# A change to a kernel

A Trainium2 kernel in raw Bass. Each change is traced through the code before it is run; then its result is given, and at the end why.

## The inputs

From the reference program:

~~~python
D_MODEL = 1024
BATCH = 1
SEQ = 512
DEPTH = 1
CHUNK = 64
N_PREV_CHUNKS = 8
BAND_CHUNKS = N_PREV_CHUNKS + 1
N_HEADS = 16
HEAD_DIM = 64
D_ATTN = N_HEADS * HEAD_DIM
D_CONV = D_MODEL
CONV_WIDTH = 3
MAX_REL = 256
D_FF = 4 * D_MODEL
N_BRANCHES = 2
EPS = 1e-6
NEG_INF = -1e30
DEPTH_2 = 2
F32 = jnp.float32
N_MIXERS = 4
GRID_W = 64
MEM_LEN = 256
NORM_EPS = 1e-6
ATT_HEADS = 16
ATT_KV_HEADS = 4
ATT_HEAD_DIM = D_MODEL // ATT_HEADS
ATT_Q_W = ATT_HEADS * ATT_HEAD_DIM
ATT_KV_W = ATT_KV_HEADS * ATT_HEAD_DIM
ROPE_THETA = 10000.0
WINDOW = 128
ATT_BLOCK = 128
NA_ROWS_MAX = 8
NA_COLS = 16
NA_QCOLS = 16
NA_KCOLS = NA_QCOLS + NA_COLS
X_HEADS = 4
X_HEAD_DIM = 128
X_W = X_HEADS * X_HEAD_DIM
HG_KEY_DIM = 128
HG_HEADS = D_MODEL // HG_KEY_DIM
HG_VAL_DIM = D_MODEL // HG_HEADS
HG_W = HG_HEADS * HG_KEY_DIM
HG_CHUNK = 16
SSM_INNER = 2 * D_MODEL
SSM_HEAD_DIM = 64
SSM_HEADS = SSM_INNER // SSM_HEAD_DIM
SSM_GROUPS = 8
SSM_HEADS_PER_GROUP = SSM_HEADS // SSM_GROUPS
def setup_inputs(seed=0):
    out = dict(first_inputs(seed))
    for name, value in second_inputs(seed + 1).items():
        if name != "x":
            out[name + "_2"] = value
    return out
def setup_inputs(seed=0):
    import zlib
    import numpy as np
    out = dict(_drawn_inputs(seed))
    spreads = {}
    factors = {'q_norm_g': 8.0,
     'k_norm_g': 8.0,
     'conv_b': 4.901,
     'b_gate': 8.0,
     'mem_norm_g_2': 4.602,
     'a_sink_2': 8.0,
     'b_lb_logits_2': 60.632,
     'ffn_conv_b_2': 4.283,
     'b_norm_g_2': 8.0}
    for name, (base, spread) in spreads.items():
        noise = np.random.default_rng([zlib.crc32(name.encode()), seed]).standard_normal(out[name].shape)
        drawn = base * np.exp(spread * noise) if base else spread * noise
        out[name] = jnp.asarray(drawn.astype(out[name].dtype))
    for name, factor in factors.items():
        out[name] = (out[name] * factor).astype(out[name].dtype)
    return out
~~~

## The kernel

This version passes the check below. Parts that the changes do not touch are left out, as marked.

~~~python
from contextlib import ExitStack, contextmanager
import numpy as np
import concourse.bass as bass
from concourse import mybir
F32 = mybir.dt.float32
F32R = mybir.dt.float32r
ALU = mybir.AluOpType
ACT = mybir.ActivationFunctionType
P = 128
T = 512
D = 1024
DT = D // P
BLOCKS = T // P
EPS = 1e-6
NEG = -1e30
RING = 4
SLOT_TILES = 8
BANKS = 4
HEADS, HEAD_DIM, CHUNK, MAX_REL = 16, 64, 64, 256
# ... lines 20 to 22 left out
MEM = 256
KV_HEADS = 4
X_HEADS = 4
FF2 = 2816 // P
HG_HEADS, HG_CHUNK = 8, 16
CHUNKS = T // HG_CHUNK
BLOCK_CHUNKS = P // HG_CHUNK
LEAD = {"qkv", "up0", "memkv", "a_in", "a_out", "ffn_in0", "b_in", "b_out", "ffn_in1"}
# ... lines 31 to 38 stand in the diff
_at = 0
for _name, _n in [
# ... lines 41 to 61 left out
class Stage:
    def __init__(self, name, cbs, kt, first_slot, first_cb, prev):
        self.name, self.cbs, self.kt = name, cbs, kt
        self.first_slot, self.first_cb, self.prev = first_slot, first_cb, prev
        self.slots = cbs * kt // SLOT_TILES
        self.lead = name in LEAD
        self.free = None
# ... lines 69 to 74 left out
    def bank(self, c):
        return (self.first_cb + c) % BANKS
class Order:
    def __init__(self, eng, own):
        self.eng, self.own, self.count, self.last = eng, own, {}, None
        self.it = self.lo = None
        self.per, self.base = {}, {}
    def wait(self):
        if self.last is not None:
            self.eng.wait_ge(*self.last)
    def __call__(self, ins, sem=None):
        sem = self.own if sem is None else sem
        ins.then_inc(sem, 1)
        self.count[sem] = self.count.get(sem, 0) + 1
        if self.it is None:
            self.last = (sem, self.count[sem])
        else:
            per = self.per[sem]
            self.last = (sem, self.it * per + (self.count[sem] - self.lo * per))
# ... lines 94 to 97 left out
        self.last = None
        before = dict(self.count)
# ... lines 100 to 112 left out
def column(buf, i):
    if isinstance(i, int):
        return buf[:, i:i + 1]
# ... lines 116 to 121 stand in the diff
        self.v, self.out_part, self.out_cols, self.last, self.dst = v, out_part, out_cols, last, dst
        self.heads_bias = heads_bias
def build(nc, stream, x_in, mem_in, consts_in, rope_in, params_in, masks_in, ext_in, out):
    stages = {}
    slot = cb = 0
    prev = None
    for name, cbs, kt in STAGES:
# ... lines 129 to 134 left out
    with ExitStack() as ctx:
        def sem(name):
            return ctx.enter_context(nc.semaphore(name))
        KB = 1024
        base = (nc.sbuf_base + 63) // 64 * 64
        def sb(name, shape, offset, dtype=F32):
            return nc.alloc_sbuf_tensor_at(name, [P] + list(shape), dtype, offset=base + offset)
# ... lines 142 to 145 left out
        h_hi = sb("h_hi", [DT, T], 64 * KB, F32R)
        h_lo = sb("h_lo", [DT, T], 80 * KB, F32R)
# ... lines 148 to 153 left out
        small = {}
# ... lines 155 to 165 left out
        rstd_in = sb("rstd_in", [T], at)
# ... lines 167 to 169 left out
        def ar(name, shape, kb, dtype=F32):
            return sb(name, shape, arena + int(kb * KB), dtype)
# ... lines 172 to 174 left out
        normed = ar("normed", [2, T], 76)
# ... lines 176 to 180 left out
        v_feat = ar("v_feat", [2, T], 64)
        toeplitz = ar("toeplitz", [2, T], 80)
        probs = ar("probs", [4, T], 84)
        probs_t = ar("probs_t", [2, T], 92)
# ... lines 185 to 191 left out
        mem = ar("mem", [DT, MEM], 80)
        mem_k = [ar(f"mem_k{i}", [X_HEADS, MEM], 80 + 8 * i) for i in range(2)]
        mem_v = [ar(f"mem_v{i}", [MEM // P, X_HEADS * P], 84 + 8 * i) for i in range(2)]
# ... lines 195 to 200 stand in the diff
        xq = ar("xq", [X_HEADS, T], 48)
        probs2 = ar("probs2", [4, T], 56)
        probs2_t = ar("probs2_t", [2, T], 64)
# ... lines 204 to 208 left out
        hg_in = [ar(f"hg_in{i}", [5, T], 24 + 10 * i) for i in range(2)]
# ... lines 210 to 218 left out
        rstd_head = ar("rstd_head", [T], 88)
# ... lines 220 to 223 left out
        def const(name, n=P):
            c = CONST_COLS[name]
            return consts[:, c:c + n]
        def param(name, i=0):
            c = PARAM_COLS[name]
            if isinstance(i, int):
                return params[:, c + i:c + i + 1]
            return params[:, bass.ds(i + c, 1)]
        acc = [ctx.enter_context(nc.psum_tensor(f"acc{i}", [P, T], F32)) for i in range(BANKS)]
        ps_s = [ctx.enter_context(nc.psum_tensor(f"ps_s{i}", [P, T], F32)) for i in range(2)]
        ps_t = ctx.enter_context(nc.psum_tensor("ps_t", [P, T], F32))
        ps_o = ctx.enter_context(nc.psum_tensor("ps_o", [P, T], F32))
        small_in = sem("small_in")
        mem_loaded = sem("mem_loaded")
        loaded = [sem(f"loaded{i}") for i in range(RING)]
        bias_in = [sem(f"bias_in{i}") for i in range(2)]
        hi_made = sem("hi_made")
        split_made = sem("split_made")
        slot_done = sem("slot_done")
        for s in stages.values():
            s.free = sem(f"free_{s.name}")
# ... lines 245 to 247 left out
        h_ready = sem("h_ready")
        o_ready = sem("o_ready")
# ... lines 250 to 259 left out
        v_ready = sem("v_ready")
# ... lines 261 to 294 left out
        units1, units_win, units_x = [], [], [[], []]
        for h in range(HEADS):
            off = HEAD_DIM * (h % 2)
            for t in range(BLOCKS):
                units1.append(Unit(
# ... lines 300 to 302 left out
                    out_part=off, out_cols=(t * P, (t + 1) * P), last=h % 2 == 1 and t == BLOCKS - 1,
                    dst=o_all[:, h // 2, :], heads_bias=(h, t == 0)))
            kv = 2 * (h // 8) + h % 2
            for t in range(BLOCKS):
                lo, hi = max(0, t - 1), min(BLOCKS, t + 2)
                m = CONST_COLS["win_mask"] + (lo - t + 1) * P
                units_win.append(Unit(
# ... lines 310 to 312 left out
                    out_part=off, out_cols=(t * P, (t + 1) * P), last=h % 2 == 1 and t == BLOCKS - 1,
                    dst=o2[:, h // 2, :]))
        for layer in range(2):
            for h in range(X_HEADS):
                for t in range(BLOCKS):
# ... lines 318 to 324 stand in the diff
            sp.dma_start(params[:], params_in).then_inc(small_in, 16)
            sp.dma_start(consts[:], consts_in).then_inc(small_in, 16)
# ... lines 327 to 331 left out
            with sp.Fori(1, n_slots // RING, 1) as it:
                for s in range(RING):
                    sp.wait_ge(split_made, it * RING + (s + 1 - RING))
# ... lines 335 to 340 left out
        def _(pool):
            def split(it, s):
                pool.wait_ge(loaded[s], it * 16 + 16)
                if not isinstance(it, int):
                    pool.wait_ge(slot_done, it * RING + (s + 1 - RING))
                raw = w_raw[:, s, :]
                hi = w_hi[:, s, :, :].rearrange("p t n -> p (t n)")
                lo = w_lo[:, s, :, :].rearrange("p t n -> p (t n)")
                nc.gpsimd.tensor_tensor(hi, raw, small["zero"][:].to_broadcast([P, D]), ALU.add).then_inc(hi_made, 1)
                pool.wait_ge(hi_made, it * RING + (s + 2))
                nc.gpsimd.tensor_tensor(lo, raw, f32(hi), ALU.subtract).then_inc(split_made, 1)
            nc.gpsimd.memset(small["zero"][:], 0.0).then_inc(hi_made, 1)
# ... lines 353 to 366 left out
        def _(pe):
# ... lines 368 to 373 left out
            def three_passes(st, ps, s, t, x_hi, x_lo, k, cols):
                hi, lo = w_hi[:, s, t, :], w_lo[:, s, t, :]
                nc.tensor.matmul(ps, hi, x_hi[:, k, 0:cols], start=(k == 0), stop=False)
                nc.tensor.matmul(ps, hi, x_lo[:, k, 0:cols], start=False, stop=False)
                mm = nc.tensor.matmul(ps, lo, x_hi[:, k, 0:cols], start=False, stop=(k == st.kt - 1))
                if t == SLOT_TILES - 1:
                    mm.then_inc(slot_done, 1)
            def bank_free(st, c):
                if isinstance(c, int) and c < BANKS:
                    if st.prev is not None:
                        pe.wait_ge(st.prev.free, st.prev.cbs - BANKS + c + 1)
                else:
                    pe.wait_ge(st.free, c - (BANKS - 1))
            def products(st, it, body, j, x_hi, x_lo, cols=T, ready=None):
                bank_free(st, it * body + j)
                for k in range(st.kt):
                    tile = j * st.kt + k
                    if tile % SLOT_TILES == 0:
                        pe.wait_ge(split_made, it * (body * st.kt // SLOT_TILES) + (st.first_slot + tile // SLOT_TILES + 1))
                    if ready is not None:
# ... lines 394 to 410 stand in the diff
                products(st, 0, st.cbs, c, x_hi, x_lo, cols, ready)
            def looped(st, body, x_hi, x_lo, ready=None, then=None):
                if st.lead:
                    lead(st, x_hi, x_lo, ready, then)
                else:
                    for j in range(body):
                        products(st, 0, body, j, x_hi, x_lo, T, ready if j == 0 else None)
                assert body % BANKS == 0 and body * st.kt // SLOT_TILES % RING == 0 and (body == BANKS or not st.lead)
                with pe.Fori(1, st.cbs // body, 1) as it:
                    for j in range(body):
                        products(st, it, body, j, x_hi, x_lo)
            def waits_for(sem_, first):
                return lambda k: pe.wait_ge(sem_, first + k + 1)
            def sum_square(i, tiles, ones, cols=T, sq=square):
                if i == 0:
                    n["rms"] += 1
                    take_t(rms_ready, n["rms"])
                pe.wait_ge(sq_ready, n["sq"] + 1)
# ... lines 429 to 439 stand in the diff
                pe.wait_ge(st.free, c + 1)
                for b in range(blocks):
                    mm = nc.tensor.transpose(ps_t[:, b * P:(b + 1) * P], src[:, b * P:(b + 1) * P], const("ident"))
                mm.then_inc(vt_done, 1)
            def rotate(st, i):
                take_t(rope_done, i + 1)
# ... lines 446 to 452 stand in the diff
                        return
                    u = units[i]
                    if u0 + i >= 2:
                        pe.wait_ge(s_used, u0 + i - 1)
                    nc.tensor.matmul(ps_s[(u0 + i) % 2][:, 0:u.width], u.q, u.k, start=True, stop=True).then_inc(s_ready, 1)
                def turn(i):
# ... lines 459 to 461 left out
                    src = p[:, (u0 + i) % 4, :]
# ... lines 463 to 465 left out
                def weigh(i):
# ... lines 467 to 476 left out
                    if u.last:
                        n["o"] += 1
# ... lines 479 to 493 stand in the diff
                block_at(st, c, h_hi, h_lo)
                for i in plan[c]:
                    sum_square(0, 1, const("pair_ones"))
                if c > 2 * DT:
                    transpose_v(st, c - 1, v_feat[:, (c - 1) % 2, :])
# ... lines 499 to 505 stand in the diff
            def proj(it):
                first = isinstance(it, int)
                for j in range(4):
                    if j % 2 == 0:
                        products(st, it, 4, j, o_hi1, o_lo1, ready=waits_for(o_ready, 0) if first and j == 0 else None)
                    else:
                        products(st, it, 4, j, y_hi, y_lo, ready=waits_for(y_ready, 0) if first and j == 1 else None)
            proj(0)
            with pe.Fori(1, st.cbs // 4, 1) as it:
                proj(it)
# ... lines 516 to 552 stand in the diff
                block_at(st, c, h_hi, h_lo)
                for i in plan[c]:
                    rotate(st, i)
                if 11 <= c <= 12:
# ... lines 557 to 575 stand in the diff
                def own(d, bank, at):
                    for b in range(BLOCKS):
# ... lines 578 to 580 left out
                def level(d, i, bank, at):
                    half = HG_CHUNK << i
# ... lines 583 to 614 left out
            def head_updates(h, d):
                bank = ps_s[1 - d]
                pe.wait_ge(v_ready, v0 + h + 1)
                pe.wait_ge(hg_s, 3 * h + 2 + d)
                pe.wait_ge(hg_ke, 2 * h + d + 1)
                for b in range(BLOCKS - 1):
                    src = b + d
# ... lines 622 to 624 left out
            def head_out(h):
                pe.wait_ge(hg_chain, h + 1)
                pe.wait_ge(o_taken, n["o"])
                for b in range(BLOCKS):
# ... lines 629 to 634 left out
                    for i, (left, right) in enumerate(parts):
                        mm = nc.tensor.matmul(ps_o[:, cols], left, right, start=(i == 0), stop=(i == len(parts) - 1))
# ... lines 637 to 644 stand in the diff
                    head_updates(h - 1, 1)
                head_in(h + 1, 1)
# ... lines 647 to 657 left out
                head_in(h + 1, 4)
# ... lines 659 to 667 stand in the diff
            n = {"sq": 0, "rms": 0, "unit": 0}
            def squared(src, cols=T, sq=square):
                bufs = sq.shape[1]
                if n["sq"] >= bufs:
                    act.wait_ge(sq_used, n["sq"] - bufs + 1)
                nc.scalar.activation(sq[:, n["sq"] % bufs, 0:cols], src, ACT.Square).then_inc(sq_ready, 1)
                n["sq"] += 1
            def root(sums, scale, eps, cols=T, dst=rms):
                act.wait_ge(sq_used, sums)
                if n["rms"]:
                    act.wait_ge(rms_used, n["rms"])
                nc.scalar.activation(dst[:, 0:cols], ps_t[:, 0:cols], ACT.Sqrt, scale=scale, bias=eps).then_inc(rms_ready, 1)
                n["rms"] += 1
            def norm(src, sem_, first, cols=T, sq=square):
                for i in range(DT):
# ... lines 683 to 689 stand in the diff
                        return
                    u, b = units[i], (u0 + i) % 4
                    act.wait_ge(s_used, u0 + i + 1)
                    nc.scalar.activation(p[:, b, 0:u.width], p[:, b, 0:u.width], ACT.Exp, scale=-1.0,
                                         bias=small["neg_max"][:, b:b + 1],
                                         accum_out=small["row_sum"][:, b:b + 1]).then_inc(p_ready, 1)
                    if u.sink is not None:
                        nc.scalar.activation(small["sink_exp"][:, b:b + 1], u.sink[0], ACT.Exp,
                                             bias=small["neg_max"][:, b:b + 1]).then_inc(sink_ready, 1)
                    if u.heads_bias is not None and i >= BLOCKS:
                        load_bias(i + BLOCKS)
                def take(i):
# ... lines 702 to 705 left out
                    nc.scalar.activation(p_t[:, b, 0:u.width], ps_t[:, 0:u.width], ACT.Copy).then_inc(pt_ready, 1)
                def load_bias(i):
# ... lines 708 to 710 left out
                    if h >= 2:
                        act.wait_ge(s_used, u0 + i - BLOCKS)
# ... lines 713 to 717 left out
                exps(1)
# ... lines 719 to 724 stand in the diff
            for i in range(DT):
                squared(x_res[:, i, :])
            root(DT, 1.0 / D, small["eps_d"][:])
            st = stages["qkv"]
            for c in range(2 * DT + 1):
                if c < 2 * DT:
                    act.wait_ge(st.free, c + 1)
                    squared(qk[:, c, :])
                if c:
# ... lines 734 to 764 stand in the diff
                if 0 <= h < HG_HEADS:
                    act.wait_ge(st.free, X_HEADS + 5 * h + j + 1)
                    t_ = hg_in[h % 2][:, j, :]
                    nc.scalar.activation(t_, t_, func).then_inc(done, 1)
            def head_in(h):
                for j in (2, 3):
                    head_act(h, j, ACT.Sigmoid, hg_sig)
                head_act(h, 0, ACT.Silu, hg_silu_q)
                head_act(h - 1, 4, ACT.Silu, hg_silu_g)
# ... lines 774 to 784 left out
            for h in range(HG_HEADS):
# ... lines 786 to 803 left out
                nc.scalar.activation(hg_v[:].rearrange("p b n -> p (b n)"), ps_t[:], ACT.Copy).then_inc(v_ready, 1)
# ... lines 805 to 816 left out
        def _(dve):
            step = Order(dve, dve_own)
            n = {"rms": 0, "v": 0, "unit": 0, "sink": 0, "vbuf": 0}
            def split(src, hi, lo, sem_, gain=None):
                step.wait()
                if gain is None:
                    step(nc.vector.tensor_copy(hi, src))
                    step.wait()
                    step(nc.vector.tensor_tensor(lo, src, f32(hi), ALU.subtract), sem_)
                else:
                    step(nc.vector.tensor_scalar(hi, src, gain, None, ALU.mult))
                    step.wait()
                    step(nc.vector.scalar_tensor_tensor(lo, src, gain, f32(hi), ALU.mult, ALU.subtract), sem_)
            def invert_rms(dst, src=rms, cols=T):
                n["rms"] += 1
# ... lines 832 to 839 stand in the diff
                for i in range(DT):
# ... lines 841 to 851 left out
            def scaled(st, c, dst, factor=None):
                cols = dst.shape[-1]
                dve.wait_ge(slot_done, st.made(c))
                step.wait()
                src, by = acc[st.bank(c)][:, 0:cols], rstd_in[:, 0:cols]
                if factor is None:
# ... lines 858 to 874 stand in the diff
                    dve.wait_ge(s_ready, u0 + i + 1)
# ... lines 876 to 905 left out
                top(0)
# ... lines 907 to 912 stand in the diff
                n["unit"] += len(units)
            for dst, value in [("eps_d", EPS), ("eps_q", HEAD_DIM * EPS), ("eps_v", EPS)]:
# ... lines 915 to 939 left out
            plan = lagged(st.cbs, BANKS, 2 * DT)
            for c in range(st.cbs):
# ... lines 942 to 948 stand in the diff
                    step(nc.vector.scalar_tensor_tensor(qk[:, i, :], qk[:, i, :], param("q_g") if i < DT else
                                                        small["k_g8"][:], rstd[:], ALU.mult, ALU.mult), qk_ready)
# ... lines 951 to 953 left out
            for d in range(2):
# ... lines 955 to 959 left out
                step.wait()
# ... lines 961 to 967 stand in the diff
                w = [param("conv_w", 8 * k + i) for k in range(3)]
                scaled(st, 3 * i, cg)
# ... lines 970 to 1005 left out
            for half in range(2):
                st = stages[f"up{half}"]
                for i in range(HALF):
# ... lines 1009 to 1011 left out
                    step(nc.vector.scalar_tensor_tensor(t_, acc[st.bank(i)][:], 0.0, rstd_in[:], ALU.max, ALU.mult), st.free)
# ... lines 1013 to 1034 stand in the diff
                def conv(i):
                    g, t_ = hid_tmp[:, i, :], ffn_tmp[:, i % 2, :]
# ... lines 1037 to 1045 left out
                def hidden(i):
                    up, t_ = hid_tmp[:, i, :], ffn_tmp[:, i % 2, :]
                    scaled(st, 2 * i + 1, up)
                    dve.wait_ge(gelu_ready, layer * FF2 + i + 1)
# ... lines 1050 to 1055 left out
                st = stages[f"ffn_out{layer}"]
                for i in range(DT):
# ... lines 1058 to 1069 stand in the diff
            plan = lagged(st.cbs, BANKS, 10)
            for c in range(st.cbs):
                if c < 10:
# ... lines 1073 to 1079 stand in the diff
                    dst = q_win[:, i, :] if i < DT else k_win[:, i - DT, :]
                    dve.wait_ge(rope_rot, i + 1)
# ... lines 1082 to 1084 left out
                    step(nc.vector.tensor_tensor(dst, dst, rope[:, 0, :], ALU.mult))
                    step.wait()
# ... lines 1087 to 1101 stand in the diff
            by_chunk = lambda ap: ap.rearrange("p (c t) -> p c t", t=HG_CHUNK)
            key, qd, grow, qb = (hg_key_f, hg_key_b), (hg_qd_f, hg_qd_b), (hg_grow_f, hg_grow_b), (hg_qb_f, hg_qb_b)
            small_of = lambda name, d: small[name + "_" + "fb"[d]]
            for t_ in [*hg_level_k, end_f, end_b]:
                step.wait()
# ... lines 1107 to 1115 stand in the diff
                    i = 8 * d + h
                    dve.wait_ge(hg_sig, 2 * h + d + 1)
# ... lines 1118 to 1186 left out
            def head_scores(h, part):
                dve.wait_ge(hg_st, 3 * h + part + 1)
                into = [hg_s_f, hg_s_b]
                def keep(d, level, bank, at, done=None):
# ... lines 1191 to 1197 left out
                    else:
                        half = HG_CHUNK << (level - 1)
                        spans = P // half // 2
                        dst = into[d][:].rearrange("p b (s x t) -> p b s x t", x=2, t=half)[:, :, :, 1 - d, :]
                        src = bank[:, at:at + T // 2].rearrange("p (b s t) -> p b s t", b=BLOCKS, t=half)
# ... lines 1203 to 1217 left out
            def head_states(h):
                for d, state in enumerate([hg_state_f, hg_state_b]):
# ... lines 1220 to 1222 left out
                    for i in range(BLOCKS - 1):
# ... lines 1224 to 1228 left out
                        else:
                            over = b + d
                            step(nc.vector.scalar_tensor_tensor(state[:, b, :], state[:, b + 2 * d - 1, :], blk[:, over:over + 1],
                                                                u_[:, b, :], ALU.mult, ALU.add), done)
            def head_out(h):
                invert_rms(rstd_head, ffn_tmp[:, 1, :])
                step.wait()
                step(nc.vector.scalar_tensor_tensor(o2[:, h, :], ps_o[:], param("b_norm_g", h), rstd_head[:], ALU.mult, ALU.mult),
                     o_taken)
# ... lines 1238 to 1245 stand in the diff
                head_queries(h)
                if h:
# ... lines 1248 to 1255 left out
                head_scores(h, 1)
                head_in(h + 1, 4)
# ... lines 1258 to 1263 stand in the diff
    k, n = w.shape
    return w.reshape(k // P, P, n // P, P).transpose(2, 0, 1, 3).reshape(-1, P, P)
# ... lines 1266 to 1271 left out
def shape_constants():
# ... lines 1273 to 1275 left out
    half = HEAD_DIM // 2
# ... lines 1277 to 1296 left out
def layout(a):
# ... lines 1298 to 1301 left out
    win = blocks["w_in"]
    conv = [win[24 + 8 * part + i] for i in range(DT) for part in (1, 2, 0)]
# ... lines 1304 to 1310 stand in the diff
    b_in = [b_in[40 + i] for i in range(X_HEADS)] + [b_in[8 * part + h] for h in range(HG_HEADS) for part in range(5)]
    def ffn_in(layer):
        return weight_tiles(a["ffn_w_in_2"][layer]).reshape(2, FF2, DT, P, P).transpose(1, 0, 2, 3, 4)
# ... lines 1314 to 1322 stand in the diff
        if name in LEAD:
            lead = tiles[at:at + BANKS * kt]
# ... lines 1325 to 1348 left out
~~~

## The check

Each version is built for the chip and then run in the instruction-level simulator with its race detector on. The run must end, and the outputs must be finite and agree with the reference within bounds. A version can fail by a data race, a semaphore race, a deadlock, NaN or inf, wrong values, a read of memory that it has not written, or a refusal by the build. The simulator fills memory that was never written with NaN and refuses most reads of bytes that still belong to an earlier tile.

## Change 1, to the kernel above

~~~diff
--- before.py
+++ after.py
@@ -31,8 +31,7 @@
 STAGES = [
     ("qkv", 24, 8), ("conv", 24, 8), ("gate", 16, 8), ("proj", 16, 8), ("out", 8, 8),
     ("up0", HALF, 8), ("down0", 8, HALF), ("up1", HALF, 8), ("down1", 8, HALF),
-    ("memkv", 16, 8),
-    ("a_in", 16, 8), ("a_out", 8, 12), ("ffn_in0", 2 * FF2, 8), ("ffn_out0", 8, FF2),
+    ("a_in", 16, 8), ("memkv", 16, 8), ("a_out", 8, 12), ("ffn_in0", 2 * FF2, 8), ("ffn_out0", 8, FF2),
     ("b_in", 44, 8), ("b_out", 8, 12), ("ffn_in1", 2 * FF2, 8), ("ffn_out1", 8, FF2),
 ]
 PARAM_COLS = {}
@@ -116,6 +115,12 @@
     return buf[:, bass.ds(i, 1)]
 def f32(ap):
     return ap.bitcast(F32)
+class Joined:
+    def __init__(self, first, tiles, second):
+        self.first, self.tiles, self.second = first, tiles, second
+    def __getitem__(self, index):
+        _, k, cols = index
+        return self.first[:, k, cols] if k < self.tiles else self.second[:, k - self.tiles, cols]
 class Unit:
     def __init__(self, q, k, width, bias, scale, sink, v, out_part, out_cols, last, dst, heads_bias=None):
         self.q, self.k, self.width, self.bias, self.scale, self.sink = q, k, width, bias, scale, sink
@@ -195,6 +200,7 @@
         o2 = ar("o2", [12, T], 0)
         o_lo2 = ar("o_lo2", [12, T], 0, F32R)
         o_hi2 = ar("o_hi2", [12, T], 24, F32R)
+        o_hi3 = Joined(ar("o_hi_x", [X_HEADS, T], 24, F32R), X_HEADS, sb("o_hi_heads", [HG_HEADS, T], 80 * KB, F32R))
         q_win = ar("q_win", [DT, T], 24)
         k_win = ar("k_win", [2, T], 40)
         v_win = ar("v_win", [BLOCKS, KV_HEADS * HEAD_DIM], 44)
@@ -318,7 +324,12 @@
                     units_x[layer].append(Unit(
                         q=xq[:, h, t * P:(t + 1) * P], k=mem_k[layer][:, h, :], width=MEM, bias=small["zero"][:].to_broadcast([P, MEM]),
                         scale=float(P) ** -0.5, sink=None, v=[mem_v[layer][:, b, h * P:(h + 1) * P] for b in range(MEM // P)],
-                        out_part=0, out_cols=(t * P, (t + 1) * P), last=t == BLOCKS - 1, dst=o2[:, DT + h, :]))
+                        out_part=0, out_cols=(t * P, (t + 1) * P), last=t == BLOCKS - 1,
+                        dst=o2[:, h + (0 if layer else DT), :]))
+        MEM_SUMS, MEM_LEAD = 2, 4
+        mem_turn = lambda c: MEM_LEAD + DT + 1 + 3 * (c - BANKS)
+        A_OUT_TURNS = [2, 3, 4, 5, 6, 7, 8, 9, 10, 12, 15]
+        B_IN_TURNS = [1, 4, 7, 10, 13]
         block = ctx.enter_context(nc.Block())
         @block.sync
         def _(sp):
@@ -394,17 +405,19 @@
                         ready(k)
                     three_passes(st, acc[st.bank(j)][:, 0:cols], (st.first_slot + tile // SLOT_TILES) % RING,
                                  tile % SLOT_TILES, x_hi, x_lo, k, cols)
-            def lead(st, x_hi, x_lo, ready, then=None, cols=T):
+            def lead_step(st, k, x_hi, x_lo, cols=T):
+                for c in range(BANKS):
+                    tile = k * BANKS + c
+                    if k == 0:
+                        bank_free(st, c)
+                    if tile % SLOT_TILES == 0:
+                        pe.wait_ge(split_made, st.first_slot + tile // SLOT_TILES + 1)
+                    three_passes(st, acc[st.bank(c)][:, 0:cols], (st.first_slot + tile // SLOT_TILES) % RING,
+                                 tile % SLOT_TILES, x_hi, x_lo, k, cols)
+            def lead(st, x_hi, x_lo, ready, then=None):
                 for k in range(st.kt):
                     ready(k)
-                    for c in range(BANKS):
-                        tile = k * BANKS + c
-                        if k == 0:
-                            bank_free(st, c)
-                        if tile % SLOT_TILES == 0:
-                            pe.wait_ge(split_made, st.first_slot + tile // SLOT_TILES + 1)
-                        three_passes(st, acc[st.bank(c)][:, 0:cols], (st.first_slot + tile // SLOT_TILES) % RING,
-                                     tile % SLOT_TILES, x_hi, x_lo, k, cols)
+                    lead_step(st, k, x_hi, x_lo)
                     if then is not None:
                         then(k)
             def block_at(st, c, x_hi, x_lo, ready=None, cols=T):
@@ -429,11 +442,9 @@
                 nc.tensor.matmul(ps_t[:, 0:cols], ones, sq[:, n["sq"] % sq.shape[1], 0:cols],
                                  start=(i == 0), stop=(i == tiles - 1)).then_inc(sq_used, 1)
                 n["sq"] += 1
-            def input_norm(cols=T):
-                def then(k):
-                    for i in [k] if k < 5 else range(5, DT) if k == 5 else []:
-                        sum_square(i, DT, const("ones"), cols)
-                return then
+            def input_norm(k):
+                for i in [k] if k < 5 else range(5, DT) if k == 5 else []:
+                    sum_square(i, DT, const("ones"))
             def transpose_v(st, c, src, blocks=BLOCKS):
                 n["v"] += 1
                 take_t(v_ready, n["v"])
@@ -446,7 +457,7 @@
                 pe.wait_ge(st.free, i + 1)
                 src = q_win[:, i, :] if i < DT else k_win[:, i - DT, :]
                 nc.tensor.matmul(ps_t[:], const("rot"), src, start=True, stop=True).then_inc(rope_rot, 1)
-            def attention(units, p, p_t):
+            def attention(units, p, p_t, also):
                 u0 = n["unit"]
                 def scores(i):
                     if i >= len(units):
@@ -479,15 +490,17 @@
                 for i in range(3):
                     scores(i)
                 for i in range(len(units)):
+                    scores(i + 3)
                     turn(i)
-                    scores(i + 3)
                     if i:
                         weigh(i - 1)
+                    for work in also.get(i, []):
+                        work()
                 weigh(len(units) - 1)
                 n["unit"] += len(units)
             st = stages["qkv"]
             pe.wait_ge(small_in, 80)
-            lead(st, h_hi, h_lo, waits_for(h_ready, 0), input_norm())
+            lead(st, h_hi, h_lo, waits_for(h_ready, 0), input_norm)
             n["h"] += DT
             plan = lagged(st.cbs, BANKS, 2 * DT)
             for c in range(BANKS, st.cbs):
@@ -499,7 +512,7 @@
             transpose_v(st, st.cbs - 1, v_feat[:, (st.cbs - 1) % 2, :])
             pe.wait_ge(v_ready, n["v"])
             pe.wait_ge(qk_ready, 2 * DT)
-            attention(units1, probs, probs_t)
+            attention(units1, probs, probs_t, {})
             looped(stages["conv"], 12, h_hi, h_lo)
             looped(stages["gate"], 4, h_hi, h_lo)
             st = stages["proj"]
@@ -516,37 +529,27 @@
             looped(stages["out"], 4, h_hi, h_lo, ready=waits_for(m_ready, 0))
             for half in range(2):
                 looped(stages[f"up{half}"], 4, h_hi, h_lo, ready=waits_for(h_ready, n["h"]),
-                       then=input_norm() if half == 0 else None)
+                       then=input_norm if half == 0 else None)
                 looped(stages[f"down{half}"], 4, u_hi, u_lo, ready=waits_for(u_ready, half * HALF))
             n["h"] += DT
-            st = stages["memkv"]
-            lead(st, h_hi, h_lo, waits_for(h_ready, n["h"]), input_norm(MEM), MEM)
-            n["h"] += DT
-            for c in range(BANKS, st.cbs):
-                block_at(st, c, h_hi, h_lo, cols=MEM)
-                if (c - 1) % 8 >= 4:
-                    transpose_v(st, c - 1, v_feat[:, (c - 1) % 2, :], MEM // P)
-            transpose_v(st, st.cbs - 1, v_feat[:, (st.cbs - 1) % 2, :], MEM // P)
             def post_norm(st, c, sq):
                 for i in lagged(st.cbs, BANKS if st.lead else 1, DT).get(c, []):
                     sum_square(i, DT, const("ones"), sq=sq)
             def conv_mlp(layer):
-                looped(stages[f"ffn_in{layer}"], 4, h_hi, h_lo, ready=waits_for(h_ready, n["h"]), then=input_norm())
+                looped(stages[f"ffn_in{layer}"], 4, h_hi, h_lo, ready=waits_for(h_ready, n["h"]), then=input_norm)
                 n["h"] += DT
                 st = stages[f"ffn_out{layer}"]
                 for c in range(st.cbs):
                     block_at(st, c, hid_hi, hid_lo, waits_for(hid_ready, layer * FF2) if c == 0 else None)
                     post_norm(st, c, ffn_tmp)
                 post_norm(st, st.cbs, ffn_tmp)
-            def mixer_out(layer):
-                st = stages["ab"[layer] + "_out"]
-                lead(st, o_hi2, o_lo2, waits_for(o_ready, DT + 12 * layer))
+            def mixer_out(st, x_hi):
                 for c in range(BANKS, st.cbs):
-                    block_at(st, c, o_hi2, o_lo2)
+                    block_at(st, c, x_hi, o_lo2)
                     post_norm(st, c, square)
                 post_norm(st, st.cbs, square)
             st = stages["a_in"]
-            lead(st, h_hi, h_lo, waits_for(h_ready, n["h"]), input_norm())
+            lead(st, h_hi, h_lo, waits_for(h_ready, n["h"]), input_norm)
             n["h"] += DT
             plan = lagged(st.cbs, BANKS, 10)
             for c in range(BANKS, st.cbs):
@@ -557,19 +560,54 @@
                     transpose_v(st, c - 1, v_feat[:, (c - 1) % 2, :])
             pe.wait_ge(v_ready, n["v"])
             pe.wait_ge(rope_ready, 10)
-            attention(units_win, probs2, probs2_t)
+            mem_st = stages["memkv"]
+            def mem_sums():
+                for i in range(DT):
+                    sum_square(i, DT, const("ones"), MEM)
+            def mem_lead(k):
+                pe.wait_ge(h_ready, n["h"] + k + 1)
+                lead_step(mem_st, k, h_hi, h_lo, MEM)
+            def mem_block(c):
+                if (c - 1) % 8 >= 4:
+                    transpose_v(mem_st, c - 1, normed[:, (c - 1) % 2, :], MEM // P)
+                if c < mem_st.cbs:
+                    block_at(mem_st, c, h_hi, h_lo, cols=MEM)
+            also = {MEM_SUMS: [mem_sums]}
+            for k in range(DT):
+                also[MEM_LEAD + k] = [lambda k=k: mem_lead(k)]
+            for c in range(BANKS, mem_st.cbs + 1):
+                also[mem_turn(c)] = [lambda c=c: mem_block(c)]
+            attention(units_win, probs2, probs2_t, also)
+            n["h"] += DT
             pe.wait_ge(st.free, st.cbs)
-            attention(units_x[0], probs2, probs2_t)
-            mixer_out(0)
+            pe.wait_ge(mem_st.free, mem_st.cbs)
+            pe.wait_ge(v_ready, n["v"])
+            st = stages["a_out"]
+            def out_lead(k):
+                pe.wait_ge(o_ready, DT + k + 1)
+                lead_step(st, k, o_hi2, o_lo2)
+            also = {}
+            for k, turn_ in enumerate(A_OUT_TURNS):
+                also[turn_] = [lambda k=k: out_lead(k)]
+            attention(units_x[0], probs2, probs2_t, also)
+            for k in range(len(A_OUT_TURNS), st.kt):
+                out_lead(k)
+            mixer_out(st, o_hi2)
             conv_mlp(0)
             st = stages["b_in"]
-            lead(st, h_hi, h_lo, waits_for(h_ready, n["h"]), input_norm())
+            lead(st, h_hi, h_lo, waits_for(h_ready, n["h"]), input_norm)
             n["h"] += DT
             pe.wait_ge(st.free, X_HEADS)
-            attention(units_x[1], probs2, probs2_t)
             def head_in(h, j):
                 if h < HG_HEADS:
                     block_at(st, X_HEADS + 5 * h + j, h_hi, h_lo)
+                else:
+                    out_lead(2 * j)
+                    out_lead(2 * j + 1)
+            def out_lead(k):
+                pe.wait_ge(o_ready, DT + 12 + k + 1)
+                lead_step(stages["b_out"], k, o_hi3, o_lo2)
+            attention(units_x[1], probs2, probs2_t, {B_IN_TURNS[j]: [lambda j=j: head_in(0, j)] for j in range(5)})
             def head_scores(h, part):
                 pe.wait_ge(hg_k, h + 1)
                 qd, key, rest = (hg_qd_f, hg_qd_b), (hg_grow_f, hg_grow_b), hg_in[h % 2][:, 2:4, :]
@@ -637,8 +675,6 @@
                 mm.then_inc(hg_o, 1)
                 n["o"] += 1
             v0 = n["v"]
-            for j in range(5):
-                head_in(0, j)
             for h in range(HG_HEADS):
                 head_in(h + 1, 0)
                 if h:
@@ -659,9 +695,11 @@
                 head_scores(h, 2)
                 head_updates(h, 0)
             head_updates(HG_HEADS - 1, 1)
+            out_lead(10)
             head_out(HG_HEADS - 1)
             sum_square(0, 1, const("ones"), sq=ffn_tmp[:, 0:1, :])
-            mixer_out(1)
+            out_lead(11)
+            mixer_out(stages["b_out"], o_hi3)
             conv_mlp(1)
         @block.scalar
         def _(act):
@@ -683,7 +721,7 @@
                     act.wait_ge(sem_, first + i + 1)
                     squared(src[:, i, 0:cols], cols, sq)
                 root(n["sq"], 1.0 / D, small["eps_d"][:], cols)
-            def attention(units, p, p_t):
+            def attention(units, p, p_t, also):
                 u0 = n["unit"]
                 def exps(i):
                     if i >= len(units):
@@ -719,6 +757,8 @@
                 for i in range(len(units)):
                     take(i)
                     exps(i + 2)
+                    if i in also:
+                        also[i]()
                 n["unit"] += len(units)
             act.wait_ge(small_in, 80)
             act.wait_ge(setup_done, 1)
@@ -734,31 +774,32 @@
                     root(DT + c, 1.0, small["eps_q"][:])
             act.wait_ge(setup_done, 2)
             nc.scalar.activation(small["lb_exp"][:], small["lb_exp"][:], ACT.Exp).then_inc(setup_act, 1)
-            attention(units1, probs, probs_t)
+            attention(units1, probs, probs_t, {})
             for c in range(2 * DT):
                 act.wait_ge(stages["gate"].free, c + 1)
                 nc.scalar.activation(gates[:, c, :], gates[:, c, :], ACT.Tanh, scale=0.5,
                                      bias=small["half_gate_b"][:, c:c + 1]).then_inc(gate_ready, 1)
             norm(x_res, stages["out"].free, 0)
             act.dma_start(mem[:], mem_in).then_inc(mem_loaded, 16)
-            act.wait_ge(mem_loaded, 16)
-            for i in range(DT):
-                squared(mem[:, i, :], MEM)
-            root(n["sq"], 1.0 / D, small["eps_d"][:], MEM)
             def gelus(layer):
                 for i in range(FF2):
                     act.wait_ge(conv_ready, layer * FF2 + i + 1)
                     t_ = ffn_tmp[:, i % 2, :]
                     nc.scalar.activation(t_, t_, ACT.Gelu_apprx_tanh).then_inc(gelu_ready, 1)
             norm(x_res, stages["down1"].free, 0)
-            attention(units_win, probs2, probs2_t)
-            attention(units_x[0], probs2, probs2_t)
+            def mem_norm():
+                act.wait_ge(mem_loaded, 16)
+                for i in range(DT):
+                    squared(mem[:, i, :], MEM)
+                root(n["sq"], 1.0 / D, small["eps_d"][:], MEM)
+            attention(units_win, probs2, probs2_t, {MEM_SUMS: mem_norm})
+            attention(units_x[0], probs2, probs2_t, {})
             norm(y_all, stages["a_out"].free, 0)
             norm(x_res, x_ready, 0)
             gelus(0)
             norm(y_all, stages["ffn_out0"].free, 0, sq=ffn_tmp)
             norm(x_res, x_ready, DT)
-            attention(units_x[1], probs2, probs2_t)
+            attention(units_x[1], probs2, probs2_t, {})
             st = stages["b_in"]
             v0 = DT + 8 + 2
             def head_act(h, j, func, done):
@@ -832,8 +873,8 @@
                 dve.wait_ge(rms_ready, n["rms"])
                 step.wait()
                 step(nc.vector.reciprocal(dst[:, 0:cols], src[:, 0:cols]), rms_used)
-            def layer_input(src, gain, cols=T):
-                for i in range(DT):
+            def layer_input(src, gain, cols=T, tiles=range(DT)):
+                for i in tiles:
                     split(src[:, i, 0:cols], h_hi[:, i, 0:cols], h_lo[:, i, 0:cols], h_ready, gain(i))
             def add_norm(gain, next_gain=None):
                 invert_rms(rstd)
@@ -858,17 +899,17 @@
                     step(nc.vector.tensor_tensor(dst, src, by, ALU.mult), st.free)
                 else:
                     step(nc.vector.scalar_tensor_tensor(dst, src, factor, by, ALU.mult, ALU.mult), st.free)
-            def feat_v(st, c, cols=T):
+            def feat_v(st, c, buf, cols=T):
                 if n["v"] >= 1:
                     dve.wait_ge(vt_done, n["v"])
-                scaled(st, c, v_feat[:, c % 2, 0:cols])
+                scaled(st, c, buf[:, c % 2, 0:cols])
             def tok_v(dst):
                 n["v"] += 1
                 dve.wait_ge(vt_done, n["v"])
                 step.wait()
                 blocks = dst.shape[1]
                 step(nc.vector.tensor_copy(dst, ps_t[:, 0:blocks * P].rearrange("p (b n) -> p b n", n=P)), v_ready)
-            def attention(units, p):
+            def attention(units, p, also):
                 u0 = n["unit"]
                 def top(i):
                     u, b = units[i], (u0 + i) % 4
@@ -907,6 +948,8 @@
                 top(1)
                 for i in range(len(units)):
                     scale(i)
+                    for work in also.get(i, []):
+                        work()
                     if i:
                         out_of(i - 1)
                 out_of(len(units) - 1)
@@ -942,7 +985,7 @@
                 if c < 2 * DT:
                     scaled(st, c, qk[:, c, :])
                 else:
-                    feat_v(st, c)
+                    feat_v(st, c, v_feat)
                 for i in plan.get(c, []):
                     invert_rms(rstd)
                     step.wait()
@@ -961,7 +1004,7 @@
                 step(nc.vector.tensor_tensor(low, ex(d, 1), one, ALU.mult))
                 step.wait()
                 step(nc.vector.tensor_scalar(one, low, -1.0, 1.0, ALU.mult, ALU.add))
-            attention(units1, probs)
+            attention(units1, probs, {})
             st = stages["conv"]
             cg, u, t_ = conv_tmp[:, 0, :], conv_tmp[:, 1, :], conv_tmp[:, 2, :]
             for i in range(DT):
@@ -1013,22 +1056,11 @@
                     step.wait()
                     step(nc.vector.tensor_tensor(t_, t_, t_, ALU.mult))
                     split(t_, u_hi[:, i, :], u_lo[:, i, :], u_ready)
-                if half == 1:
-                    dve.wait_ge(mem_loaded, 16)
-                    layer_input(mem, lambda i: param("mem_g", i), MEM)
                 st = stages[f"down{half}"]
                 for i in range(DT):
                     dve.wait_ge(slot_done, st.made(i))
                     step.wait()
                     step(nc.vector.tensor_tensor(x_res[:, i, :], acc[st.bank(i)][:], x_res[:, i, :], ALU.add), st.free)
-            invert_rms(rstd_in, cols=MEM)
-            st = stages["memkv"]
-            for layer in range(2):
-                for j in range(4):
-                    scaled(st, 8 * layer + j, mem_k[layer][:, j, :])
-                for j in range(4):
-                    feat_v(st, 8 * layer + 4 + j, MEM)
-                    tok_v(mem_v[layer][:, :, j * P:(j + 1) * P])
             def conv_mlp(layer, next_gain):
                 invert_rms(rstd_in)
                 st = stages[f"ffn_in{layer}"]
@@ -1058,12 +1090,12 @@
                     take(st, i, y_all[:, i, :])
                 add_norm(lambda i: param("norm_g", 32 * layer + 24 + i), next_gain)
             def mixer_out(layer):
-                for i in range(12):
-                    split(o2[:, i, :], o_hi2[:, i, :], o_lo2[:, i, :], o_ready)
                 st = stages["ab"[layer] + "_out"]
                 for i in range(DT):
                     take(st, i, y_all[:, i, :])
                 add_norm(lambda i: param("norm_g", 32 * layer + 8 + i), lambda i: param("norm_g", 32 * layer + 16 + i))
+            def split_out(i, o_hi):
+                split(o2[:, i, :], o_hi[:, i, 0:T], o_lo2[:, i, :], o_ready)
             layer_input(x_res, lambda i: param("norm_g", i))
             invert_rms(rstd_in)
             st = stages["a_in"]
@@ -1073,7 +1105,7 @@
                     scaled(st, c, q_win[:, c, :] if c < DT else k_win[:, c - DT, :],
                            float(HEAD_DIM) ** -0.5 if c < DT else None)
                 elif c < 12:
-                    feat_v(st, c)
+                    feat_v(st, c, v_feat)
                 else:
                     scaled(st, c, xq[:, c - 12, :])
                 for i in plan.get(c, []):
@@ -1087,15 +1119,46 @@
                     step(nc.vector.tensor_tensor(dst, dst, normed[:, 0, :], ALU.add), rope_ready)
                 if 10 <= c < 12:
                     tok_v(v_win[:, :, (c - 10) * P:(c - 9) * P])
-            attention(units_win, probs2)
-            attention(units_x[0], probs2)
+            mem_st = stages["memkv"]
+            def mem_block(c):
+                layer, j = divmod(c, 8)
+                if j < 4:
+                    scaled(mem_st, c, mem_k[layer][:, j, :])
+                else:
+                    feat_v(mem_st, c, normed, MEM)
+            def mem_tokens(c):
+                layer, j = divmod(c, 8)
+                if j >= 4:
+                    tok_v(mem_v[layer][:, :, (j - 4) * P:(j - 3) * P])
+            also = {i: [] for i in range(len(units_win))}
+            also[0].append(lambda: dve.wait_ge(mem_loaded, 16))
+            for i in range(DT):
+                also[i // 2].append(lambda i=i: layer_input(mem, lambda i: param("mem_g", i), MEM, [i]))
+            also[MEM_SUMS].append(lambda: invert_rms(rstd_in, cols=MEM))
+            for c in range(mem_st.cbs):
+                if c >= BANKS:
+                    also[mem_turn(c + 1)].append(lambda c=c: mem_tokens(c))
+            for c in range(mem_st.cbs):
+                also[mem_turn(max(c, BANKS)) + (2 if c >= BANKS else 0)].append(lambda c=c: mem_block(c))
+            attention(units_win, probs2, also)
+            also = {i: [lambda i=i: split_out(i, o_hi2)] for i in range(DT)}
+            for j in range(X_HEADS - 1):
+                also.setdefault(4 * j + 5, []).append(lambda j=j: split_out(DT + j, o_hi2))
+            attention(units_x[0], probs2, also)
+            split_out(DT + X_HEADS - 1, o_hi2)
             mixer_out(0)
             conv_mlp(0, lambda i: param("norm_g", 32 + i))
             invert_rms(rstd_in)
             st = stages["b_in"]
             for j in range(X_HEADS):
                 scaled(st, j, xq[:, j, :])
-            attention(units_x[1], probs2)
+            def head_in(h, j):
+                if h < HG_HEADS:
+                    scaled(st, X_HEADS + 5 * h + j, hg_in[h % 2][:, j, :])
+                else:
+                    for i in [range(0, 4), range(4, 7), range(7, 9), range(9, 11), ()][j]:
+                        split_out(i, o_hi3)
+            attention(units_x[1], probs2, {B_IN_TURNS[j] + 2: [lambda j=j: head_in(0, j)] for j in range(5)})
             for s_ in (hg_s_f, hg_s_b):
                 step.wait()
                 step(nc.vector.memset(s_[:], 0.0))
@@ -1107,9 +1170,6 @@
                 step(nc.vector.memset(t_[:], 0.0))
             def near_of(d, side, level):
                 return (near_f, near_b)[d][:, (3 * side + level) * CHUNKS:(3 * side + level + 1) * CHUNKS]
-            def head_in(h, j):
-                if h < HG_HEADS:
-                    scaled(st, X_HEADS + 5 * h + j, hg_in[h % 2][:, j, :])
             def head_decays(h):
                 for d in range(2):
                     f_ = hg_in[h % 2][:, 2 + d, :]
@@ -1238,8 +1298,6 @@
                 dve.wait_ge(hg_silu_g, h + 1)
                 step.wait()
                 step(nc.vector.tensor_tensor(o2[:, h, :], o2[:, h, :], hg_in[h % 2][:, 4, :], ALU.mult))
-            for j in range(5):
-                head_in(0, j)
             for h in range(HG_HEADS):
                 head_decays(h)
                 head_in(h + 1, 0)
@@ -1258,6 +1316,7 @@
                 head_scores(h, 2)
             head_states(HG_HEADS - 1)
             head_out(HG_HEADS - 1)
+            split_out(X_HEADS + HG_HEADS - 1, o_hi3)
             mixer_out(1)
             conv_mlp(1, None)
 def weight_tiles(w):
@@ -1304,7 +1363,7 @@
     proj = [blocks[w][i] for i in range(DT) for w in ("w_attn_proj", "w_conv_proj")]
     perm = [4 * (2 * (s // 8) + s % 2) + (s % 8) // 2 for s in range(HEADS)]
     cols = np.concatenate([np.arange(h * HEAD_DIM, (h + 1) * HEAD_DIM) for h in perm])
-    a_in, a_out = a["a_w_in_2"][0], a["a_w_out_2"][0]
+    a_in, a_out, b_out = a["a_w_in_2"][0], a["a_w_out_2"][0], a["b_w_out_2"][0]
     a_in = np.concatenate([a_in[:, cols], a_in[:, D:]], 1)
     a_out = np.concatenate([a_out[cols], a_out[D:]], 0)
     b_in = weight_tiles(a["b_w_in_2"][0]).reshape(-1, DT, P, P)
@@ -1314,9 +1373,8 @@
     up, down = blocks["w_up"], blocks["w_down"]
     order = [win[:24], conv, blocks["w_gate"], proj, blocks["w_out"],
              up[:HALF], down[:, :HALF], up[HALF:], down[:, HALF:],
-             weight_tiles(a["w_mem_kv_2"][0]), weight_tiles(a["w_mem_kv_2"][1]),
-             weight_tiles(a_in), weight_tiles(a_out), ffn_in(0), weight_tiles(a["ffn_w_out_2"][0]),
-             b_in, weight_tiles(a["b_w_out_2"][0]), ffn_in(1), weight_tiles(a["ffn_w_out_2"][1])]
+             weight_tiles(a_in), weight_tiles(a["w_mem_kv_2"][0]), weight_tiles(a["w_mem_kv_2"][1]), weight_tiles(a_out), ffn_in(0), weight_tiles(a["ffn_w_out_2"][0]),
+             b_in, weight_tiles(np.concatenate([b_out[D:], b_out[:D]], 0)), ffn_in(1), weight_tiles(a["ffn_w_out_2"][1])]
     tiles = np.concatenate([np.asarray(o).reshape(-1, P, P) for o in order])
     at = 0
     for name, cbs, kt in STAGES:
~~~

### Trace

1. Hunks in order.
- STAGES: `a_in` now precedes `memkv`, so slots and first_cb move.
- `Joined` class; `o_hi3` joins arena 24 KB (4 tiles) with absolute 80 KB (8 tiles).
- Layer 1 units write `dst=o2[:, h + (0 if layer else DT), :]`; turn tables added.
- PE: `lead_step` split out of `lead`; `input_norm` loses its columns argument; `attention` takes `also` and puts scores(i+3) before turn(i).
- PE: memkv moves into the window attention, a_out's lead into units_x[0], and b_in's first head into units_x[1]; b_out's lead goes into the last head's slots.
- ACT: `mem_norm` moves to turn 2.
- DVE: `layer_input` takes tiles, `feat_v` takes a buffer, `split_out` replaces the twelve splits, and mem work moves into attention.
- DVE: `head_in(8, j)` splits o2 tiles; `split_out(11)` follows the last head_out.
- Host: b_out rows become `[b_out[D:], b_out[:D]]`; tile order follows STAGES.

2. Does the weight stream match the stages? STAGES has a_in 16, memkv 16, a_out. The host list has a_in, two w_mem_kv_2 matrices (8 blocks each, 16 together), a_out. LEAD still contains both names. a_in has 16 slots, a multiple of RING. The streams agree.

3. Does the memory input overwrite h_hi/h_lo while a_in still reads them? DVE reaches `attention(units_win, probs2, also)` after its a_in loop, where every `scaled` or `feat_v` waits `slot_done` for its block, block 15 included. The increments sit on each slot's last matmul and matmuls complete in order, so all a_in reads are over. `layer_input(mem, ..., [i])` at turn i//2 is therefore safe, and rstd_in has served its last a_in block before `invert_rms(rstd_in, cols=MEM)` at turn 2.

4. Do mem and mem_k[0] collide? mem covers arena 80 to 88 KB; mem_k[0] covers 80 to 84 and mem_v[0] 84 to 88. The first overwrite is mem_block(0), at mem_turn(4) = 4+8+1 = 13. The splits of mem ended at turn 3 on DVE itself. ACT's squares precede the root that DVE waited for through rms_ready at turn 2. Closed.

5. Can the turns deadlock? PE turn 2 runs turn(2), weigh(1), then eight sums. ACT at 2 runs take(2), exps(4), then the squares and root. DVE at 2 does scale(2), tiles 4 and 5, then the invert, then out_of(1). Beyond the release of ps_t by ACT's take(2), the sums need only ACT squares, and those need only mem_loaded and sq_used. The leads run at turns 4 to 11; the last tiles are split at turn 3. For a middle trip, c = 8: PE's mem_block(8) is at turn 25 and DVE's at 27; transposition of c = 7 also falls at PE turn 25, fed by DVE's mem_block(7) at 22+2 = 24, and mem_tokens(7) is at DVE turn 25. For the last, mem_turn(16) = 49 lies below 64. bank_free for c asks for block c-4 to be freed, which DVE does at least several turns before. No cycle shows in the printed lines.

6. Layer 0 output. Units give o2[:, h//2] per pair of heads, eight turns each. In units_x[0], DVE turn i splits tile i for i = 0..7, finished window outputs. X head j ends in unit 4j+3, taken by out_of at turn 4j+4; its split sits at 4j+5. The last split, tile 11, follows the attention. o_hi2 covers 24 to 48 KB, over q_win, k_win and v_win, whose window reads preceded DVE's final out_of. xq begins at 48 KB. Closed.

7. Does o_hi3's upper part collide? `sb("o_hi_heads", ..., 80 * KB)` is exactly h_lo's 16 KB. In loop h = 7, DVE's first write there is tile 4 in head_in(8,1). DVE has already run `scaled` for b_in block 43, in head_in(7,4) of the h = 6 trip, so it waited for the final h_lo read. PE reads with `first[:, k]` for k < 4, otherwise `second[:, k-4]`, and DVE indexes the same way. `o_hi[:, i, 0:T]` is a valid triple index.

8. Which o2 tile holds which output in layer 1? The layout in use is x heads in tiles 0..3 (`h + (0 if layer else DT)`), then recurrent heads in 4..11: the host puts `b_out[D:]` first, and the last split after `head_out(7)` is `split_out(X_HEADS + HG_HEADS - 1, o_hi3)`, tile 11. So is head_out moved to o2[:, 4 + h]? Its lines appear as unchanged code: `scalar_tensor_tensor(o2[:, h, :], ps_o[:], param("b_norm_g", h), ...)`, and the hunk's context keeps `tensor_tensor(o2[:, h, :], o2[:, h, :], hg_in[h % 2][:, 4, :], ALU.mult)`. Nothing in the diff touches them.

9. Follow it by hand. After units_x[1], o2[0..3] hold the cross-attention outputs. head_out(0) writes o2[0], and so on to head_out(3) on o2[3], all before loop h = 7. In that loop head_in(8,0) does split_out 0..3, so o_hi3 tiles 0..3 carry recurrent heads 0..3 and meet the cross-attention rows of b_out. The cross-attention result is lost. Tiles 4 and 5 carry heads 4 and 5 but meet the weights of heads 0 and 1. Tiles 8 to 11 have no layer 1 writer at all: split_out(8..11) read arena 16 to 24 KB as earlier phases left it. Those bytes were written in layer 0 (o2/o_lo2 tiles 8..11), so NaN fill is not indicated; the values are finite but wrong. b_out's result is RMS-normed and added to x_res, so the error is of the order of the branch itself and reaches the output.

10. Does the same mistake also make a race? o2[:, 6] and o_lo2[:, 6] are the same bytes. DVE splits tile 6 in head_in(8,1). If DVE's head_out(6) comes later in that trip, it rewrites bytes that PE's out_lead(6), in head_in(8,3), may be reading, with only o_ready between them. The calls between head_queries and head_scores(h, 1) are left out on DVE, and likewise on PE, so that order is not settled. For tile 7, head_out(7) needs hg_o and the rms chain from PE matmuls issued after out_lead(7), and matmuls complete in order, so that write is ordered.

11. Weighing. The misplaced head outputs are certain on every schedule: the destination index stayed h while weights, splits and the x heads moved to the new order. The race on tile 6 is possible and rests on unseen lines. The remaining new accesses close by waits such as slot_done, rms_ready, o_ready, vt_done and hg_st. The forecast is finite results that disagree with the reference, with a race on tile 6 as the second possibility.

Verdict before the run: it gives wrong values (chance of passing: 4 in 100).

### Result

The version read memory that it had not written, or went out of bounds.

~~~text
RuntimeError: Attempt to read data for sbuf tensor o2_104 (id: 61) accessed memory that's potentially conflicting with
  - hid_hi_116 (line 146, 
~~~

## Trying a fix

Steps 8 and 9 found the fault. The read of o2_104 is likely split_out on a tile not yet written in layer 1, still owned by hid_hi_116; the message is cut after line 146. Both head_out instructions need tile X_HEADS + h, which matches the splits and b_out's rows.

~~~diff
--- before.py
+++ after.py
@@ -1294,9 +1294,9 @@
                 invert_rms(rstd_head, ffn_tmp[:, 1, :])
                 step.wait()
-                step(nc.vector.scalar_tensor_tensor(o2[:, h, :], ps_o[:], param("b_norm_g", h), rstd_head[:], ALU.mult, ALU.mult),
+                step(nc.vector.scalar_tensor_tensor(o2[:, X_HEADS + h, :], ps_o[:], param("b_norm_g", h), rstd_head[:], ALU.mult, ALU.mult),
                      o_taken)
                 dve.wait_ge(hg_silu_g, h + 1)
                 step.wait()
-                step(nc.vector.tensor_tensor(o2[:, h, :], o2[:, h, :], hg_in[h % 2][:, 4, :], ALU.mult))
+                step(nc.vector.tensor_tensor(o2[:, X_HEADS + h, :], o2[:, X_HEADS + h, :], hg_in[h % 2][:, 4, :], ALU.mult))
             for h in range(HG_HEADS):
                 head_decays(h)
~~~

Heads 0 to 7 now fill tiles 4 to 11, and tiles 0 to 3 keep the cross-attention outputs. Tile 10 holds head 6, whose head_out likely precedes head_in(8, 3), and tile 11 is split after head_out(7). No count or buffer size changes. The remaining risk is o_hi3 over hg_in[0] and h_lo, where left-out reads by PE or ACT could still be open; that risk is moderate to small. Chance of passing: 87 in 100.

The patched version passed the check.

The run confirms that moving both `head_out` destinations is enough for this check; the patched version was not run on a chip. It cures the fault and gives up nothing of the change: no wait was added and no overlap removed. That `head_out(6)` precedes `head_in(8, 3)`, and that the read named in the message was a `split_out`, were guesses at left-out lines, both marked as likely. Tile 6, split before `head_out(6)` wrote it, is the likely tile read: `range(4, 7)` splits it before tiles 7 and 8. Which of these bytes `hid_hi` had taken rests on lines left out.

## Why change 1 failed

The rule comes from the check: it refuses most reads of bytes that still belong to another tile, so a tile whose bytes another tensor has taken needs a write of its own before its next read. Before the change the x heads wrote tiles 8 to 11, the heads wrote tiles 0 to 7, and `mixer_out` split all twelve only after the last `head_out`. The change moved the x heads, the splits and the rows of b_out to the new numbering but left `head_out` on the old one, so tiles 6 to 11 were split before any write to them in layer 1. A chip does not check ownership: it would go on with stale or overwritten tiles and give wrong results (not run).

The trace in hindsight. The verdict before the run, wrong values, named the wrong kind of failure, though steps 8 and 9 found the cause. Step 9 took the bytes of tiles 8 to 11 to be as layer 0's mixer left them ("written in layer 0 (o2/o_lo2 tiles 8..11)") and reasoned only about NaN. It did not ask whether another buffer had taken them since, although `conv_mlp(0)` runs between the two mixers in the same reused memory. It also left out the check's other half, "refuses most reads of bytes that still belong to an earlier tile", which stops the run before any output is compared.

Step 9 also overlooked tile 7: `range(7, 9)` splits it before `head_out(7)`, which comes after the loop. Step 10 called that write ordered, but only against PE's read. The split itself came too early, so head 7's result reached no split.

The race that step 10 held possible on tile 6 is absent from the patched version. There head 6 writes tile 10, and tile 6 holds head 2, finished several trips before. No run showed that race.

Step 5 was also wrong that block c-4 is always freed several turns before: `mem_block(4)` on PE is at turn 13, and DVE frees block 0 in its own turn 13. That wait still closes, because DVE's `mem_block(0)` needs only lead matmuls that PE issued by turn 11, so the slip did not bear on the result.

To carry over. When a change renumbers tiles of a buffer in reused memory, list for each tile its writer in the current phase before its first read. A tile with none is, for most reads, a refused read in this check where another tensor has taken its bytes since, and a stale or overwritten value on a chip. A tile with a writer can still hold the wrong head, so compare the numbering of the writers with that of the readers too.
